# A change to a kernel

A Trainium2 kernel in raw Bass. Each change is traced through the code before it is run; then its result is given, and at the end why.

## The inputs

From the reference program:

~~~python
D_MODEL = 2048
BATCH = 1
SEQ = 512
DEPTH = 1
N_MIXERS = 3
HEAD_DIM = 64
N_HEADS = D_MODEL // HEAD_DIM
N_KV = N_HEADS // 8
GQA_GROUP = N_HEADS // N_KV
Q_DIM = N_HEADS * HEAD_DIM
KV_DIM = N_KV * HEAD_DIM
ATTN_SCALE = HEAD_DIM ** -0.5
BLOCK = 128
SWA_WINDOW = 128
DIL_PATTERNS = ((128, 1), (512, 4), (2048, 16))
N_DIL = len(DIL_PATTERNS)
IDX_HEADS = 16
IDX_DIM = 64
TOPK_MAX = 256
D_FF = 256 * math.ceil(8 * D_MODEL / (3 * 256))
DEEPNORM_ALPHA = (2 * DEPTH) ** 0.25
DEEPNORM_BETA = (8 * DEPTH) ** -0.25
LN_EPS = 1e-5
A_IN = Q_DIM + 2 * KV_DIM
B_IN = N_DIL * (Q_DIM + 2 * KV_DIM)
C_SPLITS = (Q_DIM, Q_DIM + KV_DIM, Q_DIM + 2 * KV_DIM,
            Q_DIM + 2 * KV_DIM + IDX_HEADS * IDX_DIM,
            Q_DIM + 2 * KV_DIM + IDX_HEADS * IDX_DIM + IDX_DIM)
C_IN = C_SPLITS[-1] + IDX_HEADS
kernel_name = 'hybrid_swa_dilated_dsa_deepnorm'
_drawn_inputs = setup_inputs
def setup_inputs(seed: int = 0) -> dict:
    key = jax.random.key(seed)
    ks = jax.random.split(key, 12)
    n_a, n_b, n_c = (_n_layers_of(m) for m in range(N_MIXERS))
    def nrm(k, shape, scale):
        return jax.random.normal(k, shape, jnp.float32) * scale
    out_scale = Q_DIM ** -0.5 * DEEPNORM_BETA
    return {
        'x': nrm(ks[0], (BATCH, SEQ, D_MODEL), 1.0),
        'a_w_in': nrm(ks[1], (n_a, D_MODEL, A_IN), D_MODEL ** -0.5),
        'a_sinks': nrm(ks[2], (n_a, N_HEADS), 0.5),
        'a_w_out': nrm(ks[3], (n_a, Q_DIM, D_MODEL), out_scale),
        'b_w_in': nrm(ks[4], (n_b, D_MODEL, B_IN), D_MODEL ** -0.5),
        'b_w_out': nrm(ks[5], (n_b, Q_DIM, D_MODEL), out_scale),
        'c_w_in': nrm(ks[6], (n_c, D_MODEL, C_IN), D_MODEL ** -0.5),
        'c_w_out': nrm(ks[7], (n_c, Q_DIM, D_MODEL), out_scale),
        'ln_g': 1.0 + nrm(ks[8], (DEPTH, 2, D_MODEL), 0.02),
        'ln_b': nrm(ks[9], (DEPTH, 2, D_MODEL), 0.02),
        'ffn_w_gate_up': nrm(ks[10], (DEPTH, D_MODEL, 2 * D_FF), D_MODEL ** -0.5),
        'ffn_w_down': nrm(ks[11], (DEPTH, D_FF, D_MODEL), D_FF ** -0.5 * DEEPNORM_BETA),
    }
def setup_inputs(seed=0):
    import zlib
    import numpy as np
    out = dict(_drawn_inputs(seed))
    spreads = {}
    factors = {'a_sinks': 3.987}
    for name, (base, spread) in spreads.items():
        noise = np.random.default_rng([zlib.crc32(name.encode()), seed]).standard_normal(out[name].shape)
        drawn = base * np.exp(spread * noise) if base else spread * noise
        out[name] = __import__('jax').numpy.asarray(drawn.astype(out[name].dtype))
    for name, factor in factors.items():
        out[name] = (out[name] * factor).astype(out[name].dtype)
    return out
~~~

## The kernel

This version passes the check below. Parts that the changes do not touch are left out, as marked.

~~~python
from contextlib import ExitStack
import concourse.bass as bass
from concourse import mybir
F32 = mybir.dt.float32
F32R = mybir.dt.float32r
I32 = mybir.dt.int32
ALU = mybir.AluOpType
ACT = mybir.ActivationFunctionType
P = 128
LN_EPS = 1e-5
DEPTH = 1
ALPHA = (2 * DEPTH) ** 0.25
HEAD_DIM = 64
N_HEADS = 32
GQA = 8
WINDOW = 128
MASKED = 1.0e30
def trunk_layer(nc, x, w_in, sinks, w_out, ln_g, ln_b, w_gu, w_dn, out):
    S, D = x.shape[1], x.shape[2]
# ... lines 20 to 22 left out
    TT = S // P
    KD = D // P
    NN = D // 512
    KVH = N_HEADS // GQA
    TPJ = GQA // 2
    GC = 4
    NG = FF // P // GC
    HS = 1024
# ... lines 31 to 33 left out
    SCALE = HEAD_DIM ** -0.5
    SLOPE = [2.0 ** (-8.0 * (r + 1) / N_HEADS) for r in range(GQA)]
# ... lines 36 to 39 left out
    wout_v = w_out.rearrange("o (k p) m -> (o p) k m", p=P)
    wgu_v = w_gu.rearrange("o (k p) m -> (o p) k m", p=P)
    wdn_v = w_dn.rearrange("o (k p) m -> (o p) k m", p=P)
    with ExitStack() as ctx:
# ... lines 44 to 49 left out
        acc = sb("acc", [P, TT, D])
        raw = sb("raw", [P, 3, 2 * HS])
        w_hi = sb("w_hi", [P, 3, HS], F32R)
        w_lo = sb("w_lo", [P, 3, HS], F32R)
        ht_hi = sb("ht_hi", [P, 4, S], F32R)
        ht_lo = sb("ht_lo", [P, 4, S], F32R)
        ident = sb("ident", [P, P])
        eps = sb("eps", [P, 1])
        stats = sb("stats", [P, TT, NN * 6])
# ... lines 59 to 88 left out
            lnb = sb2("lnb", [P, D])
            sg = sb2("sg", [P, S])
            hm = sb2("hm", [P, S])
# ... lines 92 to 99 stand in the diff
        rawv_in = sem("rawv_in")
        sinks_in = sem("sinks_in")
        ln1_in = sem("ln1_in")
# ... lines 103 to 105 left out
        hi_made = sem("hi_made")
        lo_made = sem("lo_made")
        w_used = sem("w_used")
        xt_tr = sem("xt_tr")
        xt_hi_made = sem("xt_hi_made")
        xt_lo_made = sem("xt_lo_made")
        q_hi_made = sem("q_hi_made")
        q_lo_made = sem("q_lo_made")
        kv_hi_made = sem("kv_hi_made")
        k_lo_made = sem("k_lo_made")
        v_tr = sem("v_tr")
        v_hi_made = sem("v_hi_made")
        v_lo_made = sem("v_lo_made")
        sink_set = sem("sink_set")
        bias_set = sem("bias_set")
        dist_set = sem("dist_set")
        s_done = sem("s_done")
        s_read = sem("s_read")
# ... lines 124 to 133 left out
        o_lo_made = sem("o_lo_made")
        a_sum = sem("a_sum")
        a_added = sem("a_added")
        b_sum = sem("b_sum")
        b_added = sem("b_added")
        stat_made = sem("stat_made")
# ... lines 140 to 149 left out
        waited_pool = sem("waited_pool")
        waited_pe = sem("waited_pe")
        block = ctx.enter_context(nc.Block())
        def halves(third, off):
# ... lines 154 to 159 stand in the diff
        def _(sp):
            def load(third, off, src, wait=True):
                if wait:
                    sp.wait_ge(lo_made, halves(third, off) - 4)
                n = src.shape[2]
                dst = raw[:, off % 3, :].rearrange("p (k n) -> p k n", n=n)
                sp.dma_start(dst, src).then_inc(raw_in[off % 3], 16)
            def load_q(third, off, j, i):
                load(third, off, win_v[:, :, bass.ds(512 * j + P * i, P)], wait=not first_units(third, off))
            def first_units(third, off):
                return isinstance(third, int) and 3 * third + off < 3
            def load_kv(third, off, j):
                if not first_units(third, off):
                    sp.wait_ge(lo_made, halves(third, off) - 4)
                dst = raw[:, off % 3, :].rearrange("p (k n) -> p k n", n=P)
# ... lines 175 to 182 stand in the diff
            for t in range(2, TT):
                sp.dma_start(acc[:, t, :], x_rows[:, t, :]).then_inc(x_in[t], 16)
            load_q(0, 1, 0, 0)
# ... lines 186 to 218 left out
        def _(pool):
# ... lines 220 to 228 left out
            nc.gpsimd.tensor_copy(dist[:, :], dist_i[:, :]).then_inc(consts, 1)
            pool.wait_ge(consts, 7)
            nc.gpsimd.affine_select(out=dist[:, :], in_=dist[:, :], compare_op=ALU.is_ge, fill=MASKED,
                                    base=P, pattern=[[-1, 256]], channel_multiplier=1).then_inc(consts, 1)
            pool.wait_ge(consts, 8)
            nc.gpsimd.affine_select(out=dist[:, :], in_=dist[:, :], compare_op=ALU.is_ge, fill=MASKED,
# ... lines 235 to 276 stand in the diff
                    act.wait_ge(xt_tr, 16 * phase + e + 1)
                    nc.scalar.activation(xt_hi[:, 4 * q:4 * q + 4, t * P:(t + 1) * P],
                                         ps[:, e % 8, :].rearrange("p (k n) -> p k n", n=P),
# ... lines 280 to 296 stand in the diff
                                     bias=sink_j[:, 2 * i + h:2 * i + h + 1])
                for b in range(TT):
                    c0, own = block_cols(b)
                    c1 = own + 128
                    step = nc.scalar.activation(prob[:, i % 2, h, c0:c1], prob[:, i % 2, h, c0:c1], ACT.Exp,
                                                bias=negm[:, i % 2, h, b:b + 1],
                                                accum_out=rsum[:, i % 2, h, b:b + 1])
                step.then_inc(exp_made, 1)
            def pt_evac(b, y):
                n = 384 if y % 2 else 512
                if y >= 2:
                    act.wait_ge(pv_done, 4 * b + y - 1)
                act.wait_ge(pt_tr, 4 * b + y + 1)
                nc.scalar.activation(pt_hi[:, y % 2, 0:n], ps[:, PT_BANK, 0:n], ACT.Copy).then_inc(pt_hi_made, 1)
            def o_evac(b, i):
                act.wait_ge(pv_done, 4 * b + 4)
                nc.scalar.activation(ht_hi[:, i, :], ps[:, PV_BANK, :], ACT.Copy).then_inc(o_hi_made, 1)
            def attention(j, third, last):
# ... lines 315 to 366 stand in the diff
                    nc.scalar.activation(std[:, t:t + 1], meanvar[:, t, 1:2], ACT.Sqrt,
                                         bias=eps[:, :]).then_inc(std_made, 1)
            def ffn_group(g, third, last):
                for c in range(GC):
# ... lines 371 to 400 left out
        def _(dve):
            def split_lo(third, off, h):
                dve.wait_ge(hi_made, halves(third, off) + h + 1)
                nc.vector.tensor_tensor(w_lo[:, half_slot(off, h), :], raw[:, off % 3, h * HS:(h + 1) * HS],
                                        w_hi[:, half_slot(off, h), :].bitcast(F32), ALU.subtract).then_inc(lo_made, 1)
            def xt_evac(phase):
                for e in range(16):
                    t, q = divmod(e, 4)
                    dve.wait_ge(xt_hi_made, 16 * phase + e + 1)
                    nc.vector.tensor_tensor(xt_lo[:, 4 * q:4 * q + 4, t * P:(t + 1) * P],
                                            ps[:, e % 8, :].rearrange("p (k n) -> p k n", n=P),
                                            xt_hi[:, 4 * q:4 * q + 4, t * P:(t + 1) * P].bitcast(F32),
# ... lines 413 to 431 stand in the diff
                h, half = divmod(group, 2)
                if group == 0:
                    dve.wait_ge(bias_set, a + 1)
                dve.wait_ge(s_done, 4 * a + group + 1)
                dve.sem_inc(waited_dve, 1)
                at = 0
                for b in (2 * half, 2 * half + 1):
                    n = 128 if b == 0 else 256
                    c0 = block_cols(b)[0]
                    step = nc.vector.tensor_tensor_reduce(
                        out=prob[:, i % 2, h, c0:c0 + n], in0=ps[:, SCORE_BANK[group % 2], at:at + n],
                        in1=bias[:, i % 2, h, 256 - n:256], scale=1.0, scalar=-3.0e38, op0=ALU.add, op1=ALU.max,
                        accum_out=rmax[:, i % 2, h, b:b + 1])
                    at += n
                step.then_inc(s_read, 1)
            def neg_max(j, i, h):
                if h == 0 and i == 0:
                    dve.wait_ge(sink_set, j + 1)
                dve.wait_ge(s_read, 16 * j + 4 * i + 2 * h + 2)
                nc.vector.tensor_scalar(negm[:, i % 2, h, :], rmax[:, i % 2, h, :], sink_j[:, 2 * i + h:2 * i + h + 1],
                                        -1.0, ALU.max, ALU.mult).then_inc(negm_made, 1)
            def normalise(a, i, h):
# ... lines 454 to 460 left out
                for b in range(TT):
                    c0 = block_cols(b)[0]
                    n = 128 if b == 0 else 256
                    step = nc.vector.tensor_scalar(prob[:, i % 2, h, c0:c0 + n], prob[:, i % 2, h, c0:c0 + n],
                                                   rden[:, i % 2, h, b:b + 1], None, ALU.mult)
                step.then_inc(p_made, 1)
            def pt_evac(b, y):
                n = 384 if y % 2 else 512
                dve.wait_ge(pt_hi_made, 4 * b + y + 1)
                nc.vector.tensor_tensor(pt_lo[:, y % 2, 0:n], ps[:, PT_BANK, 0:n], pt_hi[:, y % 2, 0:n].bitcast(F32),
                                        ALU.subtract).then_inc(pt_lo_made, 1)
            def o_evac(b, i):
# ... lines 473 to 560 stand in the diff
                    dve.wait_ge(std_made, done + t + 1)
                    nc.vector.reciprocal(rstd[:, t:t + 1], std[:, t:t + 1]).then_inc(rstd_made, 1)
                    dve.wait_ge(mean_made, done + t + 1)
                    nc.vector.scalar_tensor_tensor(out=acc[:, t, :], in0=acc[:, t, :], scalar=meanvar[:, t, 0:1],
                                                   in1=lng[:, :], op0=ALU.subtract, op1=ALU.mult).then_inc(centered, 1)
# ... lines 566 to 569 left out
            def ffn_group(g, third, last):
                for c in range(GC):
# ... lines 572 to 576 left out
                    nc.vector.tensor_tensor(hm[:, :], sg[:, :], ps[:, 2 * c + 1, :], ALU.mult).then_inc(hm_made, 1)
                    dve.wait_ge(h_hi_made, 4 * g + c + 1)
                    nc.vector.tensor_tensor(ht_lo[:, c, :], hm[:, :], ht_hi[:, c, :].bitcast(F32),
                                            ALU.subtract).then_inc(h_lo_made, 1)
                dve.wait_ge(b_added, 16 * g + 4)
                for n in range(NN):
# ... lines 583 to 593 stand in the diff
                attention(j, 3 * j, False)
# ... lines 595 to 600 stand in the diff
            layer_norm(1, ln2_in)
        @block.tensor
        def _(pe):
            def transpose_rows(phase):
# ... lines 605 to 618 left out
            def column_step(third, off, k, bank):
                h, kk = divmod(k, 8)
                s = half_slot(off, h)
                if kk == 0:
                    pe.wait_ge(lo_made, halves(third, off) + h + 1)
                hi = w_hi[:, s, kk * P:(kk + 1) * P]
                lo = w_lo[:, s, kk * P:(kk + 1) * P]
                nc.tensor.matmul(ps[:, bank, :], hi, xt_lo[:, k, :], start=(k == 0), stop=False)
                nc.tensor.matmul(ps[:, bank, :], hi, xt_hi[:, k, :], start=False, stop=False)
# ... lines 628 to 655 stand in the diff
                at = 0
                for b in (2 * half, 2 * half + 1):
                    n = 128 if b == 0 else 256
                    keys = slice((b + 1) * P - n, (b + 1) * P)
                    q = q_st[:, h, b * P:(b + 1) * P]
                    nc.tensor.matmul(ps[:, bank, at:at + n], q, k_lo[:, keys], start=True, stop=False)
# ... lines 662 to 673 stand in the diff
                    step = nc.tensor.transpose(ps[:, PT_BANK, at:at + P], prob[:, i % 2, h, own:own + P], ident[:, :])
                    at += P
                    if c < TT - 1:
                        prev = block_cols(c + 1)[0]
                        step = nc.tensor.transpose(ps[:, PT_BANK, at:at + P], prob[:, i % 2, h, prev:prev + P],
                                                   ident[:, :])
                        at += P
                step.then_inc(pt_tr, 1)
# ... lines 682 to 690 stand in the diff
                at = 0
                for c in (2 * half, 2 * half + 1):
                    n = 256 if c < TT - 1 else 128
# ... lines 694 to 701 left out
            def transpose_v(m, groups):
                pe.wait_ge(kv_hi_made, m + 1)
                if groups is not None:
                    pe.wait_ge(pt_lo_made, groups)
                pe.sem_inc(waited_pe, 1)
                for c in range(TT):
# ... lines 708 to 811 stand in the diff
                        if up == 0 and c == 0:
                            pe.wait_ge(b_added, 16 * g + 1)
                        if up == 0 and c == 2:
                            pe.wait_ge(b_added, 16 * g + 4)
                        for k in range(KD):
                            column_step(third, 2 * c + up, k, 2 * c + up)
                for n in range(NN):
                    for kk in range(4):
# ... lines 820 to 833 stand in the diff
            with pe.Fori(0, KVH - 1) as j:
                attention(j, 3 * j, False)
            attention(KVH - 1, 3 * (KVH - 1), True)
# ... lines 837 to 857 left out
~~~

## The check

Each version is built for the chip and then run in the instruction-level simulator with its race detector on. The run must end, and the outputs must be finite and agree with the reference within bounds. A version can fail by a data race, a semaphore race, a deadlock, NaN or inf, wrong values, a read of memory that it has not written, or a refusal by the build. The simulator fills memory that was never written with NaN and refuses most reads of bytes that still belong to an earlier tile.

## Change 1, to the kernel above

~~~diff
--- before.py
+++ after.py
@@ -92,8 +92,7 @@
         ps = ctx.enter_context(nc.psum_tensor("ps", [P, 8, 512], F32))
         SCORE_BANK = (4, 5)
         PT_BANK, PV_BANK = 6, 7
-        A_BANKS = ([1, 2, 3, 0], [4, 5, 7, 6])
-        A_BANKS_LAST = ([0, 1, 2, 3], [4, 5, 7, 6])
+        KV_BANK = 3
         B_BANKS = ([0, 1, 2, 3], [4, 5, 6, 7])
         x_in = [sem(f"x_in{t}") for t in range(TT)]
         raw_in = [sem(f"raw_in{s}") for s in range(3)]
@@ -154,6 +153,10 @@
             return 6 * third + 2 * off
         def half_slot(off, h):
             return (2 * off + h) % 3
+        def q_bank(i, last):
+            return i if i < 3 or last else 0
+        FIRST_HALF = [(0, 0), (0, 1), (0, 2), (1, 0), (1, 1), (1, 2), (0, 3), (1, 3)]
+        TILE_ORDER = [(kk, t) for t in range(TT) for kk in range(2)]
         def block_cols(b):
             return max(256 * b - 128, 0), 256 * b
         @block.sync
@@ -175,8 +178,9 @@
                 sp.dma_start(dst[:, :, 0:64], win_v[:, :, bass.ds(Q_DIM + 64 * j, 64)]).then_inc(raw_in[off % 3], 16)
                 sp.dma_start(dst[:, :, 64:128], win_v[:, :, bass.ds(Q_DIM + KV_DIM + 64 * j, 64)])\
                   .then_inc(rawv_in, 16)
-            def load_wout(third, off, j, n):
-                load(third, off, wout_v[:, bass.ds(4 * j, 4), n * 512:(n + 1) * 512])
+            def load_wout(third, off, j, r):
+                pair, part = divmod(r, 2)
+                load(third, off, wout_v[:, bass.ds(4 * j + 2 * pair, 2), part * 1024:(part + 1) * 1024])
             for t in range(2):
                 sp.dma_start(acc[:, t, :], x_rows[:, t, :]).then_inc(x_in[t], 16)
             load_kv(0, 0, 0)
@@ -235,42 +239,65 @@
                                     base=WINDOW - 1 - P, pattern=[[1, 256]], channel_multiplier=-1).then_inc(consts, 1)
             pool.wait_ge(consts, 9)
             pool.wait_ge(sinks_in, 16)
-            def kv_head(j, last):
-                pool.wait_ge(a_added, 16 * j + 1)
-                pool.sem_inc(waited_pool, 1)
-                nc.gpsimd.tensor_copy(sink_j[:, :], sink_all[:, bass.ds(GQA * j, GQA)]).then_inc(sink_set, 1)
+            def split_lo(third, off, h, wout=False):
+                pool.wait_ge(hi_made, halves(third, off) + h + 1)
+                whole = raw[:, off % 3, :]
+                hi, lo = w_hi[:, half_slot(off, h), :].bitcast(F32), w_lo[:, half_slot(off, h), :]
+                if wout:
+                    nc.gpsimd.tensor_tensor(lo.rearrange("p (k n) -> p k n", n=512),
+                                            whole.rearrange("p (k c n) -> p k c n", k=2, n=512)[:, :, h, :],
+                                            hi.rearrange("p (k n) -> p k n", n=512), ALU.subtract).then_inc(lo_made, 1)
+                else:
+                    nc.gpsimd.tensor_tensor(lo, whole[:, h * HS:(h + 1) * HS], hi, ALU.subtract).then_inc(lo_made, 1)
+            def biases(j, i):
+                if i == 0:
+                    pool.wait_ge(a_added, 32 * j + 1)
+                    pool.sem_inc(waited_pool, 1)
+                    nc.gpsimd.tensor_copy(sink_j[:, :], sink_all[:, bass.ds(GQA * j, GQA)]).then_inc(sink_set, 1)
+                if i >= 2:
+                    pool.wait_ge(s_read, 16 * j + 4 * (i - 1))
+                    pool.sem_inc(waited_pool, 1)
+                for h in range(2):
+                    step = nc.gpsimd.tensor_scalar(bias[:, i % 2, h, :], dist[:, :], -SLOPE[2 * i + h], None, ALU.mult)
+                step.then_inc(bias_set, 1)
+            def attention(j, third, last):
                 for i in range(TPJ):
-                    if i >= 2:
-                        pool.wait_ge(s_read, 16 * j + 4 * (i - 1))
-                    pool.sem_inc(waited_pool, 1)
-                    for h in range(2):
-                        step = nc.gpsimd.tensor_scalar(bias[:, i % 2, h, :], dist[:, :], -SLOPE[2 * i + h], None, ALU.mult)
-                    step.then_inc(bias_set, 1)
+                    split_lo(third, i + 2, 0, wout=(i == 3 and last))
+                    biases(j, i)
+                    split_lo(third, i + 2, 1, wout=(i == 3 and last))
                 if not last:
                     pool.wait_ge(bias_set, TPJ * j + TPJ)
                     pool.sem_inc(waited_pool, 1)
                     nc.gpsimd.tensor_scalar(dist[:, :], dist[:, :], SLOPE_STEP, None, ALU.mult).then_inc(dist_set, 1)
                     pool.wait_ge(dist_set, j + 1)
-            def scale_residual(phase, added):
-                for t in range(TT):
-                    pool.wait_ge(xt_tr, 16 * phase + 4 * t + 4)
-                    nc.gpsimd.tensor_scalar(acc[:, t, :], acc[:, t, :], ALPHA, None, ALU.mult).then_inc(added, 1)
-            scale_residual(0, a_added)
+                    for h in range(2):
+                        split_lo(third, 6, h, wout=True)
+                for r in range(4):
+                    for h in range(2):
+                        split_lo(third, (6 if last else 7) + r, h, wout=(r < 3))
+            split_lo(0, 0, 0)
+            split_lo(0, 0, 1)
+            split_lo(0, 1, 0)
+            split_lo(0, 1, 1)
             with pool.Fori(0, KVH - 1) as j:
-                kv_head(j, False)
-            kv_head(KVH - 1, True)
-            scale_residual(1, b_added)
+                attention(j, 3 * j, False)
+            attention(KVH - 1, 3 * (KVH - 1), True)
         @block.scalar
         def _(act):
-            def split_hi(third, off, h, first=False, kv=None):
+            def split_hi(third, off, h, first=False, kv=None, wout=False):
                 if h == 0:
                     act.wait_ge(raw_in[off % 3], 16 * (third + off // 3 + 1))
                     if kv is not None:
                         act.wait_ge(rawv_in, 16 * (kv + 1))
                 if not first:
                     act.wait_ge(w_used, halves(third, off) + h - 2)
-                nc.scalar.activation(w_hi[:, half_slot(off, h), :], raw[:, off % 3, h * HS:(h + 1) * HS],
-                                     ACT.Copy).then_inc(hi_made, 1)
+                if wout:
+                    nc.scalar.activation(w_hi[:, half_slot(off, h), :].rearrange("p (k n) -> p k n", n=512),
+                                         raw[:, off % 3, :].rearrange("p (k c n) -> p k c n", k=2, n=512)[:, :, h, :],
+                                         ACT.Copy).then_inc(hi_made, 1)
+                else:
+                    nc.scalar.activation(w_hi[:, half_slot(off, h), :], raw[:, off % 3, h * HS:(h + 1) * HS],
+                                         ACT.Copy).then_inc(hi_made, 1)
             def xt_evac(phase):
                 for e in range(16):
                     t, q = divmod(e, 4)
@@ -280,17 +307,18 @@
                                          ACT.Copy).then_inc(xt_hi_made, 1)
             def kv_evac(third, off, m):
                 act.wait_ge(w_used, halves(third, off) + 2)
-                nc.scalar.activation(k_hi[0:64, :], ps[0:64, 0, :], ACT.Copy)
-                nc.scalar.activation(k_hi[64:128, :], ps[0:64, 0, :], ACT.Copy)
-                nc.scalar.activation(vt[:, :], ps[64:128, 0, :], ACT.Copy).then_inc(kv_hi_made, 1)
+                nc.scalar.activation(k_hi[0:64, :], ps[0:64, KV_BANK, :], ACT.Copy)
+                nc.scalar.activation(k_hi[64:128, :], ps[0:64, KV_BANK, :], ACT.Copy)
+                nc.scalar.activation(vt[:, :], ps[64:128, KV_BANK, :], ACT.Copy).then_inc(kv_hi_made, 1)
             def v_evac(m):
                 act.wait_ge(v_tr, m + 1)
                 nc.scalar.activation(v_hi[:, :, 64:128], ps[:, PT_BANK, 0:256].rearrange("p (c d) -> p c d", d=64),
                                      ACT.Copy).then_inc(v_hi_made, 1)
-            def q_evac(third, off, i):
+            def q_evac(third, off, bank):
                 act.wait_ge(w_used, halves(third, off) + 2)
-                nc.scalar.activation(q_st[0:64, 0, :], ps[0:64, i, :], ACT.Copy, scale=SCALE).then_inc(q_hi_made, 1)
-                nc.scalar.activation(q_st[64:128, 1, :], ps[64:128, i, :], ACT.Copy, scale=SCALE).then_inc(q_hi_made, 1)
+                nc.scalar.activation(q_st[0:64, 0, :], ps[0:64, bank, :], ACT.Copy, scale=SCALE).then_inc(q_hi_made, 1)
+                nc.scalar.activation(q_st[64:128, 1, :], ps[64:128, bank, :], ACT.Copy, scale=SCALE)\
+                  .then_inc(q_hi_made, 1)
             def exps(a, i, h):
                 act.wait_ge(negm_made, 2 * a + h + 1)
                 nc.scalar.activation(esink[:, i % 2, h, :], negm[:, i % 2, h, :], ACT.Exp,
@@ -315,52 +343,36 @@
                 a = 4 * j
                 split_hi(third, 2, 0)
                 split_hi(third, 2, 1)
-                for i in range(1, 4 if last else 5):
-                    kv = j + 1 if (i == 3 and not last) else None
-                    q_evac(third, i, i - 1)
+                for i in range(1, 6):
+                    nxt = i + 2
+                    kv = j + 1 if (nxt == 5 and not last) else None
+                    wout = nxt >= (5 if last else 6)
+                    if i <= 4:
+                        q_evac(third, i, q_bank(i - 1, last))
+                    elif not last:
+                        kv_evac(third, 5, j + 1)
+                    if i >= 2:
+                        pt_evac(a + i - 2, 0)
                     if i >= 3:
                         o_evac(a + i - 3, i - 3)
-                    split_hi(third, i + 2, 0, kv=kv)
-                    if i >= 2:
-                        pt_evac(a + i - 2, 0)
-                    exps(a + i - 1, i - 1, 0)
+                    split_hi(third, nxt, 0, kv=kv, wout=wout)
                     if i >= 2:
                         pt_evac(a + i - 2, 1)
-                    split_hi(third, i + 2, 1)
+                    if i <= 4:
+                        exps(a + i - 1, i - 1, 0)
                     if i >= 2:
                         pt_evac(a + i - 2, 2)
-                    exps(a + i - 1, i - 1, 1)
+                    if i <= 4:
+                        exps(a + i - 1, i - 1, 1)
                     if i >= 2:
                         pt_evac(a + i - 2, 3)
-                if last:
-                    q_evac(third, 4, 3)
-                    o_evac(a + 1, 1)
-                    split_hi(third, 6, 0)
-                    pt_evac(a + 2, 0)
-                    exps(a + 3, 3, 0)
-                    for y in (1, 2, 3):
-                        pt_evac(a + 2, y)
-                    o_evac(a + 2, 2)
-                    exps(a + 3, 3, 1)
-                    split_hi(third, 6, 1)
-                    for y in range(4):
-                        pt_evac(a + 3, y)
-                    o_evac(a + 3, 3)
-                else:
-                    kv_evac(third, 5, j + 1)
-                    o_evac(a + 2, 2)
-                    pt_evac(a + 3, 0)
-                    split_hi(third, 7, 0)
-                    pt_evac(a + 3, 1)
-                    pt_evac(a + 3, 2)
-                    split_hi(third, 7, 1)
-                    pt_evac(a + 3, 3)
-                    o_evac(a + 3, 3)
+                    split_hi(third, nxt, 1, wout=wout)
+                o_evac(a + 3, 3)
+                if not last:
                     v_evac(j + 1)
-                first_row = 5 if last else 6
-                for n in range(1, NN):
+                for r in range(2 if last else 1, 4):
                     for h in range(2):
-                        split_hi(third, first_row + n + 1, h)
+                        split_hi(third, (6 if last else 7) + r, h, wout=(r < 3))
             def layer_norm_std(which):
                 for t in range(TT):
                     act.wait_ge(mean_made, TT * which + t + 1)
@@ -413,19 +425,19 @@
                                             ALU.subtract).then_inc(xt_lo_made, 1)
             def kv_evac(m):
                 dve.wait_ge(kv_hi_made, m + 1)
-                nc.vector.tensor_tensor(k_lo[0:64, :], ps[0:64, 0, :], k_hi[0:64, :].bitcast(F32), ALU.subtract)
-                nc.vector.tensor_tensor(k_lo[64:128, :], ps[0:64, 0, :], k_hi[0:64, :].bitcast(F32),
+                nc.vector.tensor_tensor(k_lo[0:64, :], ps[0:64, KV_BANK, :], k_hi[0:64, :].bitcast(F32), ALU.subtract)
+                nc.vector.tensor_tensor(k_lo[64:128, :], ps[0:64, KV_BANK, :], k_hi[0:64, :].bitcast(F32),
                                         ALU.subtract).then_inc(k_lo_made, 1)
             def v_evac(m):
                 dve.wait_ge(v_hi_made, m + 1)
                 nc.vector.tensor_tensor(v_lo[:, :, 64:128], ps[:, PT_BANK, 0:256].rearrange("p (c d) -> p c d", d=64),
                                         v_hi[:, :, 64:128].bitcast(F32), ALU.subtract).then_inc(v_lo_made, 1)
-            def q_evac(a, i):
+            def q_evac(a, bank):
                 for h in range(2):
                     top = slice(64 * h, 64 * h + 64)
                     other = slice(64 - 64 * h, 128 - 64 * h)
                     dve.wait_ge(q_hi_made, 2 * a + h + 1)
-                    nc.vector.scalar_tensor_tensor(out=q_st[other, h, :], in0=ps[top, i, :], scalar=SCALE,
+                    nc.vector.scalar_tensor_tensor(out=q_st[other, h, :], in0=ps[top, bank, :], scalar=SCALE,
                                                    in1=q_st[top, h, :].bitcast(F32), op0=ALU.mult,
                                                    op1=ALU.subtract).then_inc(q_lo_made, 1)
             def scores(a, i, group):
@@ -473,88 +485,96 @@
                 dve.wait_ge(o_hi_made, b + 1)
                 nc.vector.tensor_tensor(ht_lo[:, i, :], ps[:, PV_BANK, :], ht_hi[:, i, :].bitcast(F32),
                                         ALU.subtract).then_inc(o_lo_made, 1)
-            def add_parts(turn, n, third, off, banks, summed, added, norm):
-                base = 16 * turn
+            def add_wout(j, third, last, r, h, t):
+                n = 2 * (r % 2) + h
+                across = last and r == 3
+                if t == TT - 1 and (h == 1 or not across):
+                    dve.wait_ge(w_used, halves(third, (5 if last else 6) + r) + h + 1)
+                elif across:
+                    dve.wait_ge(a_sum, 24 * j + 18 + 2 * t + h + 1)
+                else:
+                    dve.wait_ge(a_sum, 24 * j + 6 * r + 3 * h + t + 1)
+                part = acc[:, t, n * 512:(n + 1) * 512]
+                bank = 4 + t if across and h else t
+                nc.vector.tensor_tensor(part, part, ps[:, bank, :], ALU.add).then_inc(a_added, 1)
+                if last and r >= 2:
+                    at = 2 * t + h if across else 4 * h + t
+                    dve.wait_ge(a_added, 4 + 32 * j + 8 * r + at + 1)
+                    nc.vector.bn_stats(stats[:, t, 6 * n:6 * n + 6], part).then_inc(stat_made, 1)
+            def attention(j, third, last):
+                a = 4 * j
+                for i in range(1, 6):
+                    tile, b = i - 1, i - 2
+                    r = i - 4 if last else i - 5
+                    if i <= 4:
+                        q_evac(a + tile, q_bank(tile, last))
+                    elif not last:
+                        kv_evac(j + 1)
+                    if i >= 2:
+                        pt_evac(a + b, 0)
+                    if i >= 3:
+                        o_evac(a + i - 3, i - 3)
+                    if r == 0:
+                        dve.wait_ge(a_added, 32 * j + 4)
+                    if i <= 4:
+                        scores(a + tile, tile, 0)
+                        scores(a + tile, tile, 1)
+                        neg_max(j, tile, 0)
+                    if i >= 2:
+                        pt_evac(a + b, 1)
+                    if r >= 0:
+                        for t in range(3):
+                            add_wout(j, third, last, r, 0, t)
+                    if i <= 4:
+                        scores(a + tile, tile, 2)
+                        scores(a + tile, tile, 3)
+                        neg_max(j, tile, 1)
+                        normalise(a + tile, tile, 0)
+                    if r >= 0:
+                        add_wout(j, third, last, r, 0, 3)
+                    if i >= 2:
+                        pt_evac(a + b, 2)
+                    if r >= 0:
+                        add_wout(j, third, last, r, 1, 0)
+                        add_wout(j, third, last, r, 1, 1)
+                    if i >= 2:
+                        pt_evac(a + b, 3)
+                    if r >= 0:
+                        add_wout(j, third, last, r, 1, 2)
+                    if i <= 4:
+                        normalise(a + tile, tile, 1)
+                    if r >= 0:
+                        add_wout(j, third, last, r, 1, 3)
+                o_evac(a + 3, 3)
+                if not last:
+                    v_evac(j + 1)
+                for r in range(2 if last else 1, 4):
+                    if last and r == 3:
+                        for t in range(TT):
+                            for h in range(2):
+                                add_wout(j, third, last, r, h, t)
+                    else:
+                        for h in range(2):
+                            for t in range(TT):
+                                add_wout(j, third, last, r, h, t)
+            def add_wdown(g, n, third, off, last):
                 for t in range(TT):
                     if t < TT - 1:
-                        dve.wait_ge(summed, 12 * turn + 3 * n + t + 1)
+                        dve.wait_ge(b_sum, 12 * g + 3 * n + t + 1)
                     else:
                         dve.wait_ge(w_used, halves(third, off) + 2)
                     part = acc[:, t, n * 512:(n + 1) * 512]
-                    nc.vector.tensor_tensor(part, part, ps[:, banks[t], :], ALU.add).then_inc(added, 1)
-                    if norm:
-                        dve.wait_ge(added, 4 + base + 4 * n + t + 1)
+                    nc.vector.tensor_tensor(part, part, ps[:, B_BANKS[n % 2][t], :], ALU.add).then_inc(b_added, 1)
+                    if last:
+                        dve.wait_ge(b_added, 4 + 16 * g + 4 * n + t + 1)
                         nc.vector.bn_stats(stats[:, t, 6 * n:6 * n + 6], part).then_inc(stat_made, 1)
-            def attention(j, third, last):
-                a = 4 * j
-                split_lo(third, 2, 0)
-                split_lo(third, 2, 1)
-                for i in range(1, 4 if last else 5):
-                    q_evac(a + i - 1, i - 1)
-                    if i >= 3:
-                        o_evac(a + i - 3, i - 3)
-                    split_lo(third, i + 2, 0)
-                    if i >= 2:
-                        pt_evac(a + i - 2, 0)
-                    scores(a + i - 1, i - 1, 0)
-                    scores(a + i - 1, i - 1, 1)
-                    neg_max(j, i - 1, 0)
-                    if i >= 2:
-                        pt_evac(a + i - 2, 1)
-                    split_lo(third, i + 2, 1)
-                    normalise(a + i - 1, i - 1, 0)
-                    scores(a + i - 1, i - 1, 2)
-                    if i >= 2:
-                        pt_evac(a + i - 2, 2)
-                    scores(a + i - 1, i - 1, 3)
-                    neg_max(j, i - 1, 1)
-                    normalise(a + i - 1, i - 1, 1)
-                    if i >= 2:
-                        pt_evac(a + i - 2, 3)
-                if last:
-                    q_evac(a + 3, 3)
-                    o_evac(a + 1, 1)
-                    split_lo(third, 6, 0)
-                    pt_evac(a + 2, 0)
-                    scores(a + 3, 3, 0)
-                    scores(a + 3, 3, 1)
-                    neg_max(j, 3, 0)
-                    pt_evac(a + 2, 1)
-                    normalise(a + 3, 3, 0)
-                    scores(a + 3, 3, 2)
-                    pt_evac(a + 2, 2)
-                    scores(a + 3, 3, 3)
-                    neg_max(j, 3, 1)
-                    pt_evac(a + 2, 3)
-                    o_evac(a + 2, 2)
-                    normalise(a + 3, 3, 1)
-                    split_lo(third, 6, 1)
-                    for y in range(4):
-                        pt_evac(a + 3, y)
-                    o_evac(a + 3, 3)
-                else:
-                    kv_evac(j + 1)
-                    o_evac(a + 2, 2)
-                    pt_evac(a + 3, 0)
-                    split_lo(third, 7, 0)
-                    pt_evac(a + 3, 1)
-                    pt_evac(a + 3, 2)
-                    split_lo(third, 7, 1)
-                    pt_evac(a + 3, 3)
-                    o_evac(a + 3, 3)
-                    v_evac(j + 1)
-                dve.wait_ge(a_added, 16 * j + 4)
-                first_row = 5 if last else 6
-                banks = A_BANKS_LAST if last else A_BANKS
-                add_parts(j, 0, third, first_row, banks[0], a_sum, a_added, last)
-                for n in range(1, NN):
-                    for h in range(2):
-                        split_lo(third, first_row + n + 1, h)
-                    add_parts(j, n, third, first_row + n, banks[n % 2], a_sum, a_added, last)
+            def scale_residual(added):
+                for t in range(TT):
+                    nc.vector.tensor_scalar(acc[:, t, :], acc[:, t, :], ALPHA, None, ALU.mult).then_inc(added, 1)
             def layer_norm(which, loaded):
                 done = TT * which
                 for t in range(TT):
-                    dve.wait_ge(stat_made, 16 * which + 12 + t + 1)
+                    dve.wait_ge(stat_made, 8 + 2 * t + 2 if which == 0 else 16 + 12 + t + 1)
                     nc.vector.bn_aggr(meanvar[:, t, :], stats[:, t, :]).then_inc(mean_made, 1)
                 dve.wait_ge(loaded, 32)
                 for t in range(TT):
@@ -583,11 +603,9 @@
                     if not (last and n == NN - 1):
                         for h in range(2):
                             split_lo(third, 2 * GC + n + 1, h)
-                    add_parts(g, n, third, 2 * GC + n, B_BANKS[n % 2], b_sum, b_added, last)
+                    add_wdown(g, n, third, 2 * GC + n, last)
             xt_evac(0)
-            for off in range(2):
-                for h in range(2):
-                    split_lo(0, off, h)
+            scale_residual(a_added)
             kv_evac(0)
             v_evac(0)
             with dve.Fori(0, KVH - 1) as j:
@@ -595,6 +613,8 @@
             attention(KVH - 1, 3 * (KVH - 1), True)
             layer_norm(0, ln1_in)
             xt_evac(1)
+            scale_residual(b_added)
+            dve.wait_ge(lo_made, halves(12, 0) + 2)
             with dve.Fori(0, NG - 1) as g:
                 ffn_group(g, 4 * g + 12, False)
             ffn_group(NG - 1, 4 * (NG - 1) + 12, True)
@@ -628,28 +648,46 @@
                 step = nc.tensor.matmul(ps[:, bank, :], lo, xt_hi[:, k, :], start=False, stop=(k == KD - 1))
                 if kk == 7:
                     step.then_inc(w_used, 1)
-            def row_step(third, off, kk, t, bank, summed):
-                h, half_k = divmod(kk, 2)
-                s = half_slot(off, h)
-                if half_k == 0 and t == 0:
+            def row_products(s, wk, kk, t, bank, first, last):
+                hi = w_hi[:, s, wk * 512:(wk + 1) * 512]
+                lo = w_lo[:, s, wk * 512:(wk + 1) * 512]
+                tok = slice(t * P, (t + 1) * P)
+                nc.tensor.matmul(ps[:, bank, :], ht_hi[:, kk, tok], lo, start=first, stop=False)
+                nc.tensor.matmul(ps[:, bank, :], ht_hi[:, kk, tok], hi, start=False, stop=False)
+                return nc.tensor.matmul(ps[:, bank, :], ht_lo[:, kk, tok], hi, start=False, stop=last)
+            def wdown_step(g, third, n, kk, t):
+                off = 2 * GC + n
+                h, wk = divmod(kk, 2)
+                if wk == 0 and t == 0:
                     pe.wait_ge(lo_made, halves(third, off) + h + 1)
-                hi = w_hi[:, s, half_k * 512:(half_k + 1) * 512]
-                lo = w_lo[:, s, half_k * 512:(half_k + 1) * 512]
-                tok = slice(t * P, (t + 1) * P)
-                nc.tensor.matmul(ps[:, bank, :], ht_hi[:, kk, tok], lo, start=(kk == 0), stop=False)
-                nc.tensor.matmul(ps[:, bank, :], ht_hi[:, kk, tok], hi, start=False, stop=False)
-                step = nc.tensor.matmul(ps[:, bank, :], ht_lo[:, kk, tok], hi, start=False, stop=(kk == 3))
-                if half_k == 1 and t == TT - 1:
+                if kk == 0 and n >= 2:
+                    pe.wait_ge(b_added, 16 * g + 4 + 4 * (n - 2) + t + 1)
+                step = row_products(half_slot(off, h), wk, kk, t, B_BANKS[n % 2][t], kk == 0, kk == 3)
+                if wk == 1 and t == TT - 1:
                     step.then_inc(w_used, 1)
                 elif kk == 3:
-                    step.then_inc(summed, 1)
+                    step.then_inc(b_sum, 1)
+            def wout_step(j, third, last, r, h, kk, t):
+                off = (5 if last else 6) + r
+                across = last and r == 3
+                bank = 4 + t if across and h else t
+                if kk == 0 and t == 0:
+                    pe.wait_ge(lo_made, halves(third, off) + h + 1)
+                if kk == 0 and across and h == 0:
+                    pe.wait_ge(a_added, 32 * j + 8 * r + t + 1)
+                elif kk == 0 and not across and (r, h) != (0, 0):
+                    pe.wait_ge(a_added, 32 * j + 8 * r + 4 * h + t + 1)
+                step = row_products(half_slot(off, h), kk, 2 * (r // 2) + kk, t, bank, kk == 0, kk == 1)
+                if kk == 1 and t == TT - 1 and (h == 1 or not across):
+                    step.then_inc(w_used, 1)
+                elif kk == 1:
+                    step.then_inc(a_sum, 1)
             def scores(a, i, j, group):
                 h, half = divmod(group, 2)
                 bank = SCORE_BANK[group % 2]
                 if i == 0 and group == 0:
                     pe.wait_ge(k_lo_made, j + 1)
-                    pe.wait_ge(a_added, 16 * j + 4)
-                elif i > 0 or group >= 2:
+                if i > 0 or group >= 2:
                     pe.wait_ge(s_read, 4 * a + group - 1)
                 if half == 0:
                     pe.wait_ge(q_lo_made, 2 * a + h + 1)
@@ -662,12 +700,14 @@
                     step = nc.tensor.matmul(ps[:, bank, at:at + n], q, k_hi[:, keys], start=False, stop=True)
                     at += n
                 step.then_inc(s_done, 1)
-            def transpose_p(b, i, y):
+            def transpose_p(b, i, j, y):
                 h, half = divmod(y, 2)
                 if half == 0:
                     pe.wait_ge(p_made, 2 * b + h + 1)
                 if i > 0 or y > 0:
                     pe.wait_ge(pt_lo_made, 4 * b + y)
+                else:
+                    pe.wait_ge(v_lo_made, j + 1)
                 at = 0
                 for c in (2 * half, 2 * half + 1):
                     own = block_cols(c)[1]
@@ -682,9 +722,7 @@
             def p_times_v(b, i, j, y):
                 h, half = divmod(y, 2)
                 if y == 0:
-                    if i == 0:
-                        pe.wait_ge(v_lo_made, j + 1)
-                    else:
+                    if i > 0:
                         pe.wait_ge(o_lo_made, b)
                 pe.wait_ge(pt_lo_made, 4 * b + y + 1)
                 cols = slice(64, 192) if h == 0 else slice(0, 128)
@@ -708,104 +746,51 @@
                     step = nc.tensor.transpose(ps[:, PT_BANK, 64 * c:64 * c + 64], vt[:, c * P:(c + 1) * P],
                                                ident[0:64, 0:64])
                 step.then_inc(v_tr, 1)
+            def beside(k, i, j):
+                tile, b = i - 1, i - 2
+                if 0 <= tile < TPJ and k in (3, 4, 6, 7):
+                    scores(4 * j + tile, tile, j, (3, 4, 6, 7).index(k))
+                if b >= 0:
+                    if k in (5, 9, 12, 15):
+                        p_times_v(4 * j + b, b, j, (5, 9, 12, 15).index(k))
+                    if k in (1, 5, 9, 12):
+                        transpose_p(4 * j + b, b, j, (1, 5, 9, 12).index(k))
             def attention(j, third, last):
-                a = 4 * j
-                pe.wait_ge(a_added, 16 * j + 1)
+                pe.wait_ge(a_added, 32 * j + 1)
                 for k in range(KD):
-                    column_step(third, 1, k, 0)
+                    column_step(third, 1, k, q_bank(0, last))
+                pe.wait_ge(a_added, 32 * j + 4)
                 for i in range(1, 4 if last else 5):
-                    bank = i % 4
                     for k in range(KD):
-                        column_step(third, 1 + i, k, bank)
-                        if k == 3:
-                            scores(a + i - 1, i - 1, j, 0)
-                        if k == 4:
-                            scores(a + i - 1, i - 1, j, 1)
-                        if k == 8:
-                            scores(a + i - 1, i - 1, j, 2)
-                        if k == 9:
-                            scores(a + i - 1, i - 1, j, 3)
-                        if i >= 2:
-                            if k == 1:
-                                transpose_p(a + i - 2, i - 2, 0)
-                            if k == 5:
-                                p_times_v(a + i - 2, i - 2, j, 0)
-                                transpose_p(a + i - 2, i - 2, 1)
-                            if k == 9:
-                                p_times_v(a + i - 2, i - 2, j, 1)
-                                transpose_p(a + i - 2, i - 2, 2)
-                            if k == 12:
-                                p_times_v(a + i - 2, i - 2, j, 2)
-                                transpose_p(a + i - 2, i - 2, 3)
-                            if k == 15:
-                                p_times_v(a + i - 2, i - 2, j, 3)
-                if last:
-                    row_units_last(j, third, a)
-                else:
-                    row_units(j, third, a)
-            PART_0 = [(0, 0), (0, 1), (0, 2), (1, 0), (1, 1), (1, 2), (0, 3), (1, 3)]
-            PART_0 += [(kk, t) for kk in (2, 3) for t in range(TT)]
-            def row_units(j, third, a):
-                for s, (kk, t) in enumerate(PART_0):
-                    if (kk, t) == (0, 0):
-                        pe.wait_ge(o_lo_made, 4 * j + 2)
-                    if (kk, t) == (2, 0):
-                        pe.wait_ge(o_lo_made, 4 * j + 3)
-                    if (kk, t) == (0, 3):
-                        pe.wait_ge(k_lo_made, j + 2)
-                    if (kk, t) == (3, 0):
+                        column_step(third, 1 + i, k, KV_BANK if i == 4 else q_bank(i, last))
+                        beside(k, i, j)
+                for r in range(4):
+                    i = r + (4 if last else 5)
+                    if r == 2:
                         pe.wait_ge(o_lo_made, 4 * j + 4)
-                    row_step(third, 6, kk, t, A_BANKS[0][t], a_sum)
-                    if s == 0:
-                        transpose_p(a + 3, 3, 0)
-                    if s in (3, 6, 9):
-                        p_times_v(a + 3, 3, j, s // 3 - 1)
-                        transpose_p(a + 3, 3, s // 3)
-                    if s == 11:
-                        p_times_v(a + 3, 3, j, 3)
-                    if s == 12:
-                        transpose_v(j + 1, 16 * j + 16)
-                pe.wait_ge(v_lo_made, j + 2)
-                other_row_units(j, third, 6, A_BANKS)
-            def row_units_last(j, third, a):
-                for s, (kk, t) in enumerate(PART_0):
-                    if t == 0:
-                        pe.wait_ge(o_lo_made, 4 * j + kk + 1)
-                    if (kk, t) == (0, 3):
-                        pe.wait_ge(q_lo_made, 8 * j + 8)
-                    row_step(third, 5, kk, t, A_BANKS_LAST[0][t], a_sum)
-                    if s == 1:
-                        transpose_p(a + 2, 2, 0)
-                    if s == 3:
-                        scores(a + 3, 3, j, 0)
-                    if s == 4:
-                        scores(a + 3, 3, j, 1)
-                    if s == 5:
-                        p_times_v(a + 2, 2, j, 0)
-                        transpose_p(a + 2, 2, 1)
-                    if s == 6:
-                        scores(a + 3, 3, j, 2)
-                    if s == 7:
-                        p_times_v(a + 2, 2, j, 1)
-                        transpose_p(a + 2, 2, 2)
-                        scores(a + 3, 3, j, 3)
-                        p_times_v(a + 2, 2, j, 2)
-                        transpose_p(a + 2, 2, 3)
-                        p_times_v(a + 2, 2, j, 3)
-                    if s == 11:
-                        transpose_p(a + 3, 3, 0)
-                        for y in range(3):
-                            p_times_v(a + 3, 3, j, y)
-                            transpose_p(a + 3, 3, y + 1)
-                        p_times_v(a + 3, 3, j, 3)
-                other_row_units(j, third, 5, A_BANKS_LAST)
-            def other_row_units(j, third, first, banks):
-                for n in range(1, NN):
-                    for kk in range(4):
+                    if last and r == 3:
+                        pe.wait_ge(lo_made, halves(third, 5 + r) + 2)
                         for t in range(TT):
-                            if kk == 0 and n >= 2:
-                                pe.wait_ge(a_added, 16 * j + 4 + 4 * (n - 2) + t + 1)
-                            row_step(third, first + n, kk, t, banks[n % 2][t], a_sum)
+                            for h in range(2):
+                                for kk in range(2):
+                                    wout_step(j, third, last, r, h, kk, t)
+                        continue
+                    for h in range(2):
+                        for s, (kk, t) in enumerate(FIRST_HALF if (r, h) == (0, 0) else TILE_ORDER):
+                            if (r, h) == (0, 0) and (kk, t) == (0, 0):
+                                pe.wait_ge(o_lo_made, 4 * j + 1)
+                            if (r, h) == (0, 0) and (kk, t) == (1, 0):
+                                pe.wait_ge(o_lo_made, 4 * j + 2)
+                            if (r, h) == (0, 0) and (kk, t) == (0, 3):
+                                if last:
+                                    pe.wait_ge(q_lo_made, 8 * j + 8)
+                                else:
+                                    pe.wait_ge(k_lo_made, j + 2)
+                            wout_step(j, third, last, r, h, kk, t)
+                            if i <= 5:
+                                beside(8 * h + s, i, j)
+                            if not last and r == 1 and 8 * h + s == 2:
+                                transpose_v(j + 1, 16 * j + 16)
             def ffn_group(g, third):
                 for c in range(GC):
                     for up in range(2):
@@ -820,14 +805,12 @@
                         if n == 0:
                             pe.wait_ge(h_lo_made, 4 * g + max(kk + 1, 2))
                         for t in range(TT):
-                            if kk == 0 and n >= 2:
-                                pe.wait_ge(b_added, 16 * g + 4 + 4 * (n - 2) + t + 1)
-                            row_step(third, 2 * GC + n, kk, t, B_BANKS[n % 2][t], b_sum)
+                            wdown_step(g, third, n, kk, t)
             pe.wait_ge(consts, 2)
             transpose_rows(0)
             pe.wait_ge(xt_lo_made, 16)
             for k in range(KD):
-                column_step(0, 0, k, 0)
+                column_step(0, 0, k, KV_BANK)
             transpose_v(0, None)
             pe.wait_ge(k_lo_made, 1)
             pe.wait_ge(v_lo_made, 1)
~~~

### Trace

1. Hunks in order.
 - Constants: `A_BANKS` goes, `KV_BANK = 3` comes; PSUM banks 0 to 7.
 - Helpers: `q_bank`, `FIRST_HALF`, `TILE_ORDER`.
 - SP: `load_wout` now takes two k-rows by 1024 columns.
 - GpSimd: takes over `split_lo` for attention (raw, w_hi, w_lo, `lo_made`), `biases`; loses `scale_residual`.
 - ScalarE: `split_hi` with `wout`, KV in bank 3, reordered loop.
 - VectorE: `add_wout` (`a_sum`, `w_used`, `a_added`, `stat_made`), new loop, `add_wdown`, `scale_residual`, a `lo_made` wait before the FFN.
 - TensorE: `row_products`, `wdown_step`, `wout_step`, `beside`, moved `v_lo_made` wait, new `attention`.

2. Layout of the w_out units. `load_wout` with r=3 gives pair 1, part 1: k rows 4j+2 and 4j+3, columns 1024 to 2047. That is [P, 2, 1024], 2048 elements, the whole raw slot. The split takes `[:, :, h, :]` with k=2, c=2, n=512, so half h holds two k rows of 512 columns, 1024 in all. `wout_step` uses `kk` for the weight and `2 * (r // 2) + kk` for ht; `add_wout` uses n = 2*(r%2)+h. Rows and columns agree.

3. Does the GpSimd split overwrite a live w_lo slot? Half number g waits `hi_made` g+1, and ScalarE made that half only after `w_used` >= g-2, so halves up to g-3 are consumed. Three slots are therefore enough. SP reuses raw at `halves - 4`, after both halves of unit u-3 were split, which covers the reads across the whole slot. The operands are all SBUF, so the GpSimd ban on PSUM is respected.

4. Numbering of splits. Not last: ScalarE does off 2, then nxt 3 to 7, then 7+r = 8, 9, 10; GpSimd does 2 to 5, 6, then 7 to 10. Last: ScalarE does 2, 3 to 7, then 8, 9; GpSimd does 2 to 5, then 6 to 9. The `wout` flags match on both: 6 to 9 not last, 5 to 8 last. Off 9 of third 9 is half 72 = `halves(12, 0)`, FFN unit 0, which explains VectorE's new wait for 74.

5. Bank reuse, head not last. Bank 0 for tile 0 waits `a_added` 32j+1: with 4 scalings and 32 adds per head that is add (3,1,0) of the head before. Banks 1 to 3 come after `32 * j + 4`. Tile 3 reuses bank 0; scores of tile 0 had waited `q_lo_made`. KV in bank 3 is guarded by `k_lo_made` j+2 before (0,3). `wout_step` waits 32j+8r+4h+t+1, which is the add of the preceding half on bank t. These close.

6. Attention queue order, i=5 not last. TensorE transposes y=0 at k=1, multiplies at k=5 after `pt_lo_made`, then transposes y=1. VectorE does pt_evac 0, o_evac, pt_evac 1, then adds t=0 to 2, whose sums finish at s=3, 4, 5. At k=8 TensorE needs 32j+5, the first of these adds. At k=12 it needs pt_evac 2, behind add t=3, whose `w_used` came at k=7. No cycle there. The v transpose at r=1 waits all 16 groups, and the moved `v_lo_made` wait stands before the next use of PT_BANK.

7. Last head, r=0, i=4: scores at k=3, 4, 6, 7 and adds interleave the same way; `o_lo_made` 4j+2 at s=3 needs VectorE's o_evac, which follows only pt_evac 0 (transposed at k=1). Closed.

8. Scaling on VectorE: it follows `xt_evac`, whose 16 `xt_hi_made` waits stand after the transposes that read acc. GpSimd's bias and sink rewrite waits 32j+1, after the prior head's scores and normalisations. Both hold.

9. Last head, r=3 (`across`), the only unit in a different order. Banks t for h=0 and 4+t for h=1; banks 4 to 7 are free since `o_lo_made` 4j+4 was awaited at r=2. How many increments does the unit make? `wout_step` says `if kk == 1 and t == TT - 1 and (h == 1 or not across): step.then_inc(w_used, 1)`, else at kk=1 `a_sum`. For `across`: t=0 gives two `a_sum`, t=1 two, t=2 two, t=3 h=0 one more, seven in all, and t=3 h=1 gives one `w_used`. VectorE's largest `a_sum` wait is 24j+18+6+0+1 = 24j+25, which equals 18+7 for the head. That side agrees.

10. Now `w_used`. Each column unit adds two (kk=7 in each half), each ordinary row unit two. For third=9, units 0 to 27+7=34 make 35 units, 70 counts, equal to `halves(9, 8)` = 54+16. The `across` unit at off 8 adds one, giving 71. VectorE's `add_wout(3, 1, 3)` takes the first branch: t=3 and h=1, so it waits for `halves(third, 5 + 3) + 1 + 1` = 72.

11. Can another increment supply the 72nd? The printed sources of `w_used` are `column_step`, `wdown_step` and `wout_step`. The FFN is next. Its first column waits `b_added` 16g+1 with g=0, and `b_added` is first raised by VectorE's `scale_residual(b_added)`, placed after `attention`, `layer_norm(0)` and `xt_evac(1)` on the very queue that is stopped. ScalarE's `split_hi(9, 9, 1)` needs 72+1-2 = 71 and does get through, but it raises only `hi_made`. The left-out lines of `transpose_rows` hold no weight half to consume; the printed code gives no other source. TensorE waits for VectorE and VectorE for TensorE.

12. Before that point: `stat_made` for r=3 in (t,h) order gives 8+2t+2, which matches the layer-norm wait, and `bn_stats` waits 4+32j+8r+at+1, its own add. No earlier fault showed in steps 2 to 9. The single missing `w_used` is certain on every schedule, at the last add of the attention, so a run that never ends is the forecast.

Verdict before the run: it deadlocks (chance of passing: 4 in 100).

### Result

The version deadlocked.

~~~text
DeadlockException: Deadlock detected!
simulate(): machine quiescent with 58 timeline(s) still parked — deadlock:
  core 0 I-2083: parked on SemWait { wait: SyncWait { sync_type: semaphore, id: 115, ant_name: Some("w_used"), wait_mode: sem_ge_imm, wait_value: Some(72), wait_reg: None }, receive_overhead_ns: 7 }
[cut]
~~~

## Trying a fix

Steps 9 to 11 found it: the message's `w_used` wait for 72 matches `add_wout(3, 1, 3)`, while TensorE stops at 71. The cut message names no engine. The `across` unit owes one increment per half; half 0 is last read at t=3, h=0.

~~~diff
--- before.py
+++ after.py
@@ -489,5 +489,5 @@
                 n = 2 * (r % 2) + h
                 across = last and r == 3
-                if t == TT - 1 and (h == 1 or not across):
+                if t == TT - 1:
                     dve.wait_ge(w_used, halves(third, (5 if last else 6) + r) + h + 1)
                 elif across:
@@ -679,5 +679,5 @@
                     pe.wait_ge(a_added, 32 * j + 8 * r + 4 * h + t + 1)
                 step = row_products(half_slot(off, h), kk, 2 * (r // 2) + kk, t, bank, kk == 0, kk == 1)
-                if kk == 1 and t == TT - 1 and (h == 1 or not across):
+                if kk == 1 and t == TT - 1:
                     step.then_inc(w_used, 1)
                 elif kk == 1:
~~~

The last unit now raises `w_used` to 71 after half 0's last read and to 72 after half 1's, so all later counts align with `halves(12, 0)`. `a_sum` receives six increments there, and VectorE's largest wait on it is 24j+24. The add at t=3, h=0 waits for 71 instead. The remaining risk is a second fault in the unreached layer norm or FFN, whose left-out waits cannot be recounted. Chance of passing: 86 in 100.

The patched version passed the check.

The run confirms that the two guards together cure the deadlock in the simulator; the patched version was not run on a chip, and neither guard was tested alone. No order is added: the add at t=3, h=0 waits for the same TensorE step under another semaphore, and no overlap or part of the change is given up. `wdown_step` already raises `w_used` once per half, so it needs no mending.

## Why change 1 failed

The rule comes from the code: later waits reckon two `w_used` increments per unit, through `halves`, so a unit that gives one leaves its own closing wait unmet where, as here (step 11), every later increment lies behind that wait. Before the change `row_step` raised `w_used` at `half_k == 1 and t == TT - 1`, in both halves of each row unit.

A chip would hang too: the Trainium skill's page on debugging hangs lists an unsatisfiable set of semaphore waits as a cause. This was not run.

The trace in hindsight. Steps 9 to 11 decided it, and they hold: the increments were counted against the wait, and the other raisers were shown to lie behind the stopped queue.

Step 7's "follows only pt_evac 0" is false, since in that pass VectorE's `q_evac` also stands before `o_evac`. It needs only the finished off-4 columns, so the conclusion holds.

Step 9's "the only unit in a different order" is false as worded, since the first half of each r=0 unit follows `FIRST_HALF` and not `TILE_ORDER`. That half still ends on (1, 3) and raises `w_used` there; only the `across` unit mixes its two halves, so the count in step 9 holds.

Step 11 rested partly on left-out `transpose_rows` lines and said so; the message agrees with it. The pass of the patched version supports the conclusions of steps 2 to 8 and step 12 in the simulator only, and the run showed no second fault.

To carry over. When one special unit reorders its steps or shares its completion signals differently, recount the increments it gives to each semaphore and compare them with the per-unit constant that every later wait assumes.
